# A change to a kernel

A Trainium2 kernel in raw Bass. Each change is traced through the code before it is run; then its result is given, and at the end why.

## The inputs

From the reference program:

~~~python
D_MODEL = 1024
BATCH = 1
SEQ = 256
DEPTH = 1
MIX_WIDTH = D_MODEL
HEAD_DIM = 64
ATTN_WIDTH = MIX_WIDTH // 2
N_ATTN_HEADS = ATTN_WIDTH // HEAD_DIM
CONV_WIDTH = MIX_WIDTH - ATTN_WIDTH
CONV_GROUPS = 8
CONV_KERNEL = 31
MOBA_BLOCK = 256
MOBA_TOPK = 3
Q_CHUNK = 32
N_BUCKETS = 32
MAX_DISTANCE = 1024
FFN_HIDDEN = 2816
FFN_CONV = 3
EPS = 1e-6
NEG = -1e30
kernel_name = "hymba_moba_conformer_convffn_adaln"
_drawn_inputs = setup_inputs
def setup_inputs(seed: int = 0) -> dict:
    key = jax.random.key(seed)
    ks = jax.random.split(key, 20)
    D, F = D_MODEL, FFN_HIDDEN
    n_in = 3 * ATTN_WIDTH + 2 * CONV_WIDTH
    nrm = jax.random.normal
    f32 = jnp.float32
    return {
        "x": nrm(ks[0], (BATCH, SEQ, D), f32),
        "c": nrm(ks[1], (BATCH, D), f32),
        "rel_bias": 0.5 * nrm(ks[2], (N_ATTN_HEADS, N_BUCKETS), f32),
        "ada_w": 0.5 * D ** -0.5 * nrm(ks[3], (DEPTH, D, 6 * D), f32),
        "ada_b": 0.02 * nrm(ks[4], (DEPTH, 6 * D), f32),
        "norm1_g": 1.0 + 0.05 * nrm(ks[5], (DEPTH, D), f32),
        "w_in": D ** -0.5 * nrm(ks[6], (DEPTH, D, n_in), f32),
        "q_norm_g": 1.0 + 0.05 * nrm(ks[7], (DEPTH, HEAD_DIM), f32),
        "k_norm_g": 1.0 + 0.05 * nrm(ks[8], (DEPTH, HEAD_DIM), f32),
        "conv_dw_w": CONV_KERNEL ** -0.5 * nrm(ks[9], (DEPTH, CONV_KERNEL, CONV_WIDTH), f32),
        "conv_dw_b": 0.02 * nrm(ks[10], (DEPTH, CONV_WIDTH), f32),
        "conv_norm_g": 1.0 + 0.05 * nrm(ks[11], (DEPTH, CONV_WIDTH), f32),
        "conv_norm_b": 0.02 * nrm(ks[12], (DEPTH, CONV_WIDTH), f32),
        "w_out": MIX_WIDTH ** -0.5 * nrm(ks[13], (DEPTH, MIX_WIDTH, D), f32),
        "norm2_g": 1.0 + 0.05 * nrm(ks[14], (DEPTH, D), f32),
        "w_up": D ** -0.5 * nrm(ks[15], (DEPTH, D, 2 * F), f32),
        "ffn_dw_w": FFN_CONV ** -0.5 * nrm(ks[16], (DEPTH, FFN_CONV, 2 * F), f32),
        "ffn_dw_b": 0.02 * nrm(ks[17], (DEPTH, 2 * F), f32),
        "w_down": F ** -0.5 * nrm(ks[18], (DEPTH, F, D), f32),
    }
def setup_inputs(seed=0):
    import zlib
    import numpy as np
    out = dict(_drawn_inputs(seed))
    spreads = {}
    factors = {'rel_bias': 2.933,
     'ada_b': 2.775,
     'norm1_g': 6.585,
     'q_norm_g': 8.0,
     'k_norm_g': 8.0,
     'conv_dw_b': 8.0,
     'conv_norm_g': 7.189,
     'conv_norm_b': 29.733,
     'norm2_g': 3.757,
     'ffn_dw_b': 8.0}
    for name, (base, spread) in spreads.items():
        noise = np.random.default_rng([zlib.crc32(name.encode()), seed]).standard_normal(out[name].shape)
        drawn = base * np.exp(spread * noise) if base else spread * noise
        out[name] = __import__('jax').numpy.asarray(drawn.astype(out[name].dtype))
    for name, factor in factors.items():
        out[name] = (out[name] * factor).astype(out[name].dtype)
    return out
~~~

## The kernel

This version passes the check below. Parts that the changes do not touch are left out, as marked.

~~~python
import math
from contextlib import ExitStack
import numpy as np
import concourse.bass as bass
from concourse import mybir
D_MODEL, SEQ = 1024, 256
HEADS, HEAD_DIM = 8, 64
CONV_TAPS, FFN_TAPS = 31, 3
FFN_HIDDEN = 2816
N_BUCKETS, MAX_DISTANCE = 32, 1024
EPS, NEG = 1e-6, -1e30
P = 128
KT = D_MODEL // P
ST = SEQ // P
CT = D_MODEL // 2 // P
FT = FFN_HIDDEN // P
SLOT = 2048
# ... lines 18 to 23 left out
ADA_AFTER = {("conv", 2): 1, ("conv", 3): 1, ("qk", 0): 1, ("qk", 1): 1, ("qk", 2): 1, ("qk", 3): 2}
# ... lines 25 to 27 left out
STREAM = [("ada", 0), ("conv", 0), ("ada", 1), ("ada", 2), ("conv", 1),
          ("ada", 3), ("ada", 4), ("ada", 5), ("ada", 6), ("ada", 7), ("conv", 2)]
_ada = KT
for _s in [("conv", j) for j in range(FIRST, CT)] + [("qk", j) for j in range(CT)] + [("v", 0), ("v", 1)]:
    if _s not in STREAM:
        STREAM.append(_s)
    for _ in range(ADA_AFTER.get(_s, 0)):
        STREAM.append(("ada", _ada))
        _ada += 1
ADA_LATE = range(_ada, 3 * KT)
# ... lines 38 to 49 stand in the diff
for _name, _n in [("c", KT), ("norm1_g", KT), ("norm2_g", KT), ("sh1_b", KT), ("sc1_b", KT), ("sh2_b", KT),
                  ("sc2_b", KT), ("conv_w", CT * CONV_TAPS), ("conv_b", CT), ("gn_g", CT), ("gn_b", CT),
# ... lines 52 to 67 left out
def hymba_layer(nc, stream, x_t, x_rows, cols_in, ada_b_gates, rel_bias, out):
# ... lines 69 to 71 left out
    gate_rows = nc.dram_tensor("gate_rows", [2, 512], f32, kind="Internal").ap()
    ctx = ExitStack()
    with ctx:
        def sb(name, shape, dt=f32):
            return ctx.enter_context(nc.sbuf_tensor(name, shape, dt))
        def sem(name):
            return ctx.enter_context(nc.semaphore(name))
        bank = [ctx.enter_context(nc.psum_tensor(f"bank{i}", [P, 512], f32)) for i in range(8)]
        raw = sb("raw", [P, RAW, SLOT])
# ... lines 81 to 87 left out
        gate = sb("gate", [P, 2, D_MODEL])
        cols = sb("cols", [P, N_COLS])
        silu_c = sb("silu_c", [P, KT])
        gates_b = sb("gates_b", [P, 512])
        mod_rows = sb("mod_rows", [P, 512])
        scale = sb("scale", [P, 2, KT])
        shift = sb("shift", [P, 2, KT])
        rms = sb("rms", [P, SEQ])
        rinv = sb("rinv", [P, SEQ])
        ident = sb("ident", [P, P])
        ones = sb("ones", [P, P])
# ... lines 99 to 104 left out
        bias_rows = sb("bias_rows", [HEADS, 384])
        bias = sb("bias", [P, HEADS, SEQ])
# ... lines 107 to 112 stand in the diff
        qk_sq = gate[:, :, :].rearrange("p i (a b) -> p (i a) b", a=2)
        qk_rows = mod_rows
# ... lines 115 to 119 left out
        v = gate[:, 1, :].rearrange("p (t n) -> p t n", t=ST)
# ... lines 121 to 126 left out
        g1 = sb("g1", [P, KT])
# ... lines 128 to 140 left out
        raw_ready = [sem(f"raw_ready{i}") for i in range(RAW)]
        cols_ready, xt_left, xt_right, x_again = (sem(s) for s in ("cols_ready", "xt_left", "xt_right", "x_again"))
        gates_b_ready, table_ready, table_negated = sem("gates_b_ready"), sem("table_ready"), sem("table_negated")
        rows_filled, rows_stored, bias_ready = sem("rows_filled"), sem("rows_stored"), sem("bias_ready")
        norm1_copied, norm1_turned, norm1_read, norm1_scale = (
            sem(s) for s in ("norm1_copied", "norm1_turned", "norm1_read", "norm1_scale"))
        qk_rs_hi, gn_rs_hi, groups_ready = sem("qk_rs_hi"), sem("gn_rs_hi"), sem("groups_ready")
        pool_step, ones_ready, consts_ready = sem("pool_step"), sem("ones_ready"), sem("consts_ready")
        ada_used, w_used = sem("ada_used"), sem("w_used")
        lo_pool, lo_shared = sem("lo_pool"), sem("lo_shared")
        hi_piece, lo_piece = sem("hi_piece"), sem("lo_piece")
        hi_done, lo_done = sem("hi_done"), sem("lo_done")
        silu_c_ready, xsq_left, xsq_right, ssq_ready, rms_ready = (
            sem(s) for s in ("silu_c_ready", "xsq_left", "xsq_right", "ssq_ready", "rms_ready"))
        mod_rows_ready, mod_cols_ready = sem("mod_rows_ready"), sem("mod_cols_ready")
# ... lines 156 to 161 stand in the diff
        qk_raw, qk_sq_ready, qk_ssq, qk_rows_out, qk_rows_turned, qk_std, qk_inverted, qk_turned, qk_rs, qk_bc, qk_normed = (
            sem(s) for s in ("qk_raw", "qk_sq_ready", "qk_ssq", "qk_rows_out", "qk_rows_turned", "qk_std", "qk_inverted", "qk_turned", "qk_rs", "qk_bc", "qk_normed"))
        v_ready, rinv_ready, xhat_ready, mixed = sem("v_ready"), sem("rinv_ready"), sem("xhat_ready"), sem("mixed")
        scores, biased, exped, inverted, weighed, turned, turned_copied, attended, att_hi, att_lo = (
            sem(s) for s in ("scores", "biased", "exped", "inverted", "weighed", "turned", "turned_copied", "attended",
                             "att_hi", "att_lo"))
        gn_mean, gn_centred, gn_sq, gn_ssq, gn_rows_out, gn_rows_turned, gn_std, gn_inverted, gn_turned, gn_rs, gn_bc, gn_scaled, gn_silu, mix_hi, mix_lo = (
            sem(s) for s in ("gn_mean", "gn_centred", "gn_sq", "gn_ssq", "gn_rows_out", "gn_rows_turned", "gn_std", "gn_inverted", "gn_turned", "gn_rs", "gn_bc", "gn_scaled",
                             "gn_silu", "mix_hi", "mix_lo"))
        x2_cols, x2_sq, x2_sum, x2_ssq, x2_std, x2_rs, x2_diag, x2_diag_act, x2_bc, x2_scaled, xn2_hi, xn2_lo, x2_turned, x2_rows = (
            sem(s) for s in ("x2_cols", "x2_sq", "x2_sum", "x2_ssq", "x2_std", "x2_rs", "x2_diag", "x2_diag_act", "x2_bc", "x2_scaled",
                             "xn2_hi", "xn2_lo", "x2_turned", "x2_rows"))
        tap2, tap1, tap0, gated, hidden, hid_hi_ready, hid_lo_ready, down_done = (
            sem(s) for s in ("tap2", "tap1", "tap0", "gated", "hidden", "hid_hi_ready", "hid_lo_ready", "down_done"))
        out_part, out_ready, out_left, stored = sem("out_part"), sem("out_ready"), sem("out_left"), sem("stored")
        def col(name, i=0):
            a, _ = COLS[name]
            return cols[:, a + i:a + i + 1]
        def cols_of(name):
            a, n = COLS[name]
            return cols[:, a:a + n]
# ... lines 183 to 190 stand in the diff
            else:
                eng.wait_ge(lo_done, DVE_LOW.index(m) + 1)
# ... lines 193 to 197 left out
        ROWS = [(0, P, P), (P, 384, 0)]
        GN_BANK = (6, 3)
# ... lines 200 to 205 stand in the diff
        block = ctx.enter_context(nc.Block())
        @block.sync
        def _(sp):
# ... lines 209 to 241 stand in the diff
            sp.wait_ge(out_left, 1)
            sp.dma_start(out[ST - 1, :, 512:768], out_rows[:, 2 * ST - 1, 0:256]).then_inc(stored, 16)
            sp.wait_ge(stored, 16 * (2 * ST + 1))
        @block.gpsimd
        def _(pool):
# ... lines 247 to 252 left out
            nc.gpsimd.memset(ones[:, :], 1.0).then_inc(ones_ready, 1)
# ... lines 254 to 299 left out
            def gn_square(g):
                pool.wait_ge(gn_centred, g + 1)
                for c in (2 * g, 2 * g + 1):
                    nc.gpsimd.tensor_tensor(xmod[:, c, :], conv[:, c, :], conv[:, c, :], ALU.mult).then_inc(gn_sq, 1)
# ... lines 304 to 310 left out
            for n in range(1, 4):
                pool.wait_ge(x2_sq, n + 1)
# ... lines 313 to 318 stand in the diff
                                    ALU.add).then_inc(out_left, 1)
        @block.scalar
        def _(act):
            def split_hi(m):
                if m >= len(SPLIT):
                    return
                arrived(act, *SPLIT[m])
                if m >= PARTS:
                    act.wait_ge(w_used, m - PARTS + 1)
                nc.scalar.activation(w_hi[:, m % PARTS, :], slot(*SPLIT[m]), ACT.Copy).then_inc(hi_done, 1)
# ... lines 329 to 333 left out
            nc.scalar.activation(silu_c[:, :], cols_of("c"), ACT.Silu).then_inc(silu_c_ready, 1)
            nc.scalar.activation(spare[:, 1:2], eps[:, :], ACT.Sqrt)
            act.wait_ge(consts_ready, 1)
            nc.scalar.activation(from_group[:, :, :], groups, ACT.Copy).then_inc(groups_ready, 1)
            act.wait_ge(table_ready, 16)
            nc.scalar.activation(table_neg[:, :], table[:, :], ACT.Copy, scale=-1.0).then_inc(table_negated, 1)
# ... lines 340 to 381 left out
            def after(m):
                kind, i = SPLIT[m]
# ... lines 384 to 408 left out
            def turn_copy(h):
# ... lines 410 to 412 left out
                nc.scalar.activation(prob_t[:, h % 2, :], bank[h % 2][:, 0:384], ACT.Copy).then_inc(turned_copied, 1)
            def att_hi_part(j):
                act.wait_ge(attended, j + 1)
                nc.scalar.activation(act_hi[:, j, :], bank[5][:, 0:SEQ], ACT.Copy).then_inc(att_hi, 1)
            def gn_rows():
                act.wait_ge(gn_ssq, 1)
                nc.scalar.activation(qk_rows[:, 0:SEQ], bank[6][:, 0:SEQ], ACT.Copy).then_inc(gn_rows_out, 1)
            def gn_deviation():
                act.wait_ge(gn_rows_turned, 1)
                by_group = bank[6][:, SEQ:].rearrange("p (t j r) -> p t j r", t=ST, j=CT)[:, :, :, 0:2]
                nc.scalar.activation(gn_stat[:, :].rearrange("p (t j r) -> p t j r", t=ST, j=CT), by_group,
                                     ACT.Sqrt, scale=1.0 / 64, bias=eps[:, :]).then_inc(gn_std, 1)
            def g1_out():
                act.wait_ge(gates_turned, 1)
# ... lines 427 to 440 stand in the diff
            for p in range(PAIRS):
# ... lines 442 to 445 left out
                if p == 0:
                    act.wait_ge(w_used, SP_AT["v", 1] + 1)
                    for t in range(ST):
                        nc.scalar.activation(v[:, t, :], bank[4 + t][:, :], ACT.Copy).then_inc(v_ready, 1)
                elif p == 3:
                    nc.scalar.activation(spare[:, 0:1], eps[:, :], ACT.Silu)
                turn_copy(2 * p)
                turn_copy(2 * p + 1)
                if p == 0:
                    g1_out()
                elif p == 1:
                    mod_rows_out()
                    split_hi(SP_AT["out", 1])
                elif p == 2:
                    split_hi(SP_AT["out", 2])
# ... lines 461 to 463 left out
            split_hi(SP_AT["up", 0])
            nc.scalar.activation(half2[:, 0:1], eps[:, :], ACT.Sqrt)
            split_hi(SP_AT["up", 1])
# ... lines 467 to 473 left out
            nc.scalar.activation(diag[:, 1, :], ident[:, :], ACT.Copy, scale=rinv2[:, 1:2]).then_inc(x2_diag_act, 1)
            for k in range(KT):
                act.wait_ge(x2_scaled, k + 1)
                nc.scalar.activation(act_hi[:, k, :], xmod[:, k, :], ACT.Identity, bias=shift[:, 1, k:k + 1]).then_inc(xn2_hi, 1)
# ... lines 478 to 481 left out
            def tap_two(t):
# ... lines 483 to 485 left out
                for g in range(2):
                    nc.scalar.activation(ug[:, t % 2, g, :], bank[UP_BANK[t % 2][g]][:, 0:SEQ], ACT.Identity,
                                         scale=col("ffn_w", (g * FT + t) * FFN_TAPS + 2),
# ... lines 489 to 497 left out
            m0 = SP_AT["up", 0]
# ... lines 499 to 510 left out
        def _(dve):
# ... lines 512 to 541 left out
            def norm1_columns(k):
                dve.wait_ge(norm1_turned, k + 1)
                columns = bank[6 + k % 2]
                nc.vector.tensor_tensor(shift[:, 0, k:k + 1], columns[:, 2 * k:2 * k + 1], col("sh1_b", k), ALU.add)
                nc.vector.tensor_tensor(scale[:, 0, k:k + 1], columns[:, 2 * k + 1:2 * k + 2], col("sc1_b", k),
                                        ALU.add).then_inc(norm1_read, 1)
                dve.wait_ge(norm1_read, k + 1)
# ... lines 549 to 565 stand in the diff
                dve.wait_ge(xhat_ready, k + 1)
                nc.vector.tensor_scalar(xmod[:, k, :], xt[:, k, :], scale[:, 0, k:k + 1], shift[:, 0, k:k + 1],
                                        ALU.mult, ALU.add).then_inc(xn_full, 1)
# ... lines 569 to 572 left out
                elif k == 2:
                    split_lo_first(1)
                elif k == KT - 1:
                    split_lo(FIRST)
            done_taps, glus = [0], [0]
            def taps(n):
                for n_tap in range(done_taps[0], min(done_taps[0] + n, len(TAPS))):
# ... lines 580 to 587 left out
                    to = conv_sum(j) if i < CONV_TAPS - 1 else conv[:, j, :]
# ... lines 589 to 591 left out
            def after(m):
                kind, j = SPLIT[m]
# ... lines 594 to 611 left out
            def gn_scale():
                dve.wait_ge(gn_sq, CT)
                for j in range(CT):
                    dve.wait_ge(gn_bc, j // 2 + 1)
                    half = slice((j % 2) * SEQ, (j % 2) * SEQ + SEQ)
                    nc.vector.scalar_tensor_tensor(conv[:, j, :], conv[:, j, :], col("gn_g", j),
                                                   bank[GN_BANK[j // 2]][:, half], ALU.mult, ALU.mult).then_inc(gn_scaled, 1)
            def mix_parts():
                for j in range(CT):
                    dve.wait_ge(gn_silu, j + 1)
                    nc.vector.tensor_copy(act_hi[:, CT + j, :], xmod[:, CT + j, :]).then_inc(mix_hi, 1)
# ... lines 623 to 626 left out
            def qk_normalise(j):
                dve.wait_ge(qk_bc, j + 1)
                dve.wait_ge(qk_raw, j + 1)
                for part, gain in enumerate((q_gain[:, :], col("k_g"))):
                    cut = slice(part * SEQ, (part + 1) * SEQ)
                    nc.vector.scalar_tensor_tensor(qk[:, j, cut], qk[:, j, cut], gain, bank[j % 2][:, cut], ALU.mult,
                                                   ALU.mult).then_inc(qk_normed, 1)
# ... lines 634 to 637 left out
            nc.vector.tensor_copy(rstd_hi[:, :], bank[6][0:16, SEQ:2 * SEQ]).then_inc(qk_rs_hi, 1)
            dve.wait_ge(qk_rs_hi, 1)
# ... lines 640 to 648 stand in the diff
            qk_normalise(2)
            qk_normalise(3)
            def add_bias(h):
# ... lines 652 to 654 left out
                for t, (a, b, c) in enumerate(ROWS):
                    n = 2 * h + t
                    nc.vector.tensor_tensor_reduce(prob[:, h % 2, a:b], bank[h % 2][:, a:b], bias[:, h, SEQ - 1 - c::-1],
                                                   1.0, -2 * NEG, ALU.add, ALU.min, npeak[:, n:n + 1]).then_inc(biased, 1)
# ... lines 659 to 681 left out
            for p in range(PAIRS):
# ... lines 683 to 686 left out
                weigh(2 * p)
                if p >= 1:
# ... lines 689 to 698 stand in the diff
                dve.wait_ge(mixed, n // 2 + 1 if n < 6 else n - 2)
                nc.vector.scalar_tensor_tensor(xt[:, n, :], out_sum(n), g1[:, n:n + 1], xt[:, n, :], ALU.mult,
                                               ALU.add).then_inc(x2_cols, 1)
            for n in range(KT):
                x2_column(n)
            m, cut = SP_AT["up", 1], slice(0, SHARED_K * 2 * P)
            dve.wait_ge(hi_done, m + 1)
            arrived(dve, "up", 1)
            dve.wait_ge(w_used, m - PARTS + 1)
            nc.vector.tensor_tensor(w_lo[:, m % PARTS, cut], slot("up", 1)[:, cut], w_hi[:, m % PARTS, cut].bitcast(f32),
# ... lines 709 to 712 left out
            nc.vector.tensor_scalar(diag[:, 0, :], ident[:, :], rinv2[:, 0:1], None, ALU.mult).then_inc(x2_diag, 1)
            def xn2_scaled(k):
                dve.wait_ge(x2_bc, 1)
                nc.vector.scalar_tensor_tensor(xmod[:, k, :], xt[:, k, :], scale[:, 1, k:k + 1], bank[5][:, SEQ:2 * SEQ],
                                               ALU.mult, ALU.mult).then_inc(x2_scaled, 1)
# ... lines 718 to 728 left out
            nc.vector.tensor_tensor(w_lo[:, m % PARTS, cut], slot("up", 1)[:, cut], w_hi[:, m % PARTS, cut].bitcast(f32),
                                    ALU.subtract).then_inc(lo_done, 1)
            def earlier_taps(t):
                for g in range(2):
                    dve.wait_ge(tap2, 2 * t + g + 1)
                    nc.vector.scalar_tensor_tensor(ug[:, t % 2, g, 1:], bank[UP_BANK[t % 2][g]][:, 0:SEQ - 1],
                                                   col("ffn_w", (g * FT + t) * FFN_TAPS + 1), ug[:, t % 2, g, 1:],
                                                   ALU.mult, ALU.add).then_inc(tap1, 1)
                for g in range(2):
                    dve.wait_ge(tap1, 2 * t + g + 1)
                    nc.vector.scalar_tensor_tensor(ug[:, t % 2, g, 2:], bank[UP_BANK[t % 2][g]][:, 0:SEQ - 2],
                                                   col("ffn_w", (g * FT + t) * FFN_TAPS), ug[:, t % 2, g, 2:],
                                                   ALU.mult, ALU.add).then_inc(tap0, 1)
            def gate_hidden(t):
# ... lines 743 to 745 left out
                nc.vector.tensor_tensor(hid[:, t % 2, :], ug[:, t % 2, 0, :], silu_g[:, t % 2, :],
                                        ALU.mult).then_inc(hidden, 1)
            def hid_low(t):
                dve.wait_ge(hid_hi_ready, t + 1)
                if t >= 4:
                    dve.wait_ge(w_used, SP_AT["down", t // 2 - 2] + 1)
                nc.vector.tensor_tensor(hid_lo[:, t % 4, :], hid[:, t % 2, :], hid_hi[:, t % 4, :].bitcast(f32),
                                        ALU.subtract).then_inc(hid_lo_ready, 1)
            m0 = SP_AT["up", 0]
            for m in range(m0, len(SPLIT)):
# ... lines 756 to 762 stand in the diff
            dve.wait_ge(gate2_ready, 32)
            dve.wait_ge(x2_rows, 2 * ST)
            for i in range(2 * ST - 1):
                half = slice((i % 2) * 512, (i % 2) * 512 + 512)
# ... lines 767 to 769 left out
                nc.vector.tensor_tensor(tmp[:, i % 2, :], bank[i][:, :], gate[:, 0, half], ALU.mult).then_inc(out_part, 1)
                dve.wait_ge(out_part, i + 1)
                nc.vector.tensor_tensor(out_rows[:, i, :], xr[:, i // 2, half], tmp[:, i % 2, :], ALU.add).then_inc(out_ready, 1)
            dve.wait_ge(down_done, 2 * ST)
            dve.wait_ge(out_ready, 2)
            for a in (0, 256):
                nc.vector.tensor_tensor(tmp[:, 1, a:a + 256], bank[2 * ST - 1][:, a:a + 256], gate[:, 0, 512 + a:768 + a],
                                        ALU.mult).then_inc(out_part, 1)
            dve.wait_ge(out_part, 2 * ST + 1)
            nc.vector.tensor_tensor(out_rows[:, 2 * ST - 1, 256:], xr[:, ST - 1, 768:], tmp[:, 1, 256:],
                                    ALU.add).then_inc(out_ready, 1)
        @block.tensor
        def _(pe):
# ... lines 783 to 790 left out
            def acts(k, a, n):
                return act_hi[:, k, a:a + n], act_lo[:, k, a:a + n]
# ... lines 793 to 807 stand in the diff
                last.then_inc(mod_cols_ready, 1)
            def keep_clock(n, to):
                for _ in range(n):
                    nc.tensor.transpose(bank[to][:, 0:P], ident[:, :], ident[:, :])
            pe.wait_ge(ones_ready, 1)
            for _ in range(8):
                nc.tensor.matmul(bank[3][:, 0:P], ones[:, :], ones[:, :], start=True, stop=True)
            for k in range(KT):
                pe.wait_ge(xsq_left if k < KT // 2 else xsq_right, 1)
                last = nc.tensor.matmul(bank[7][:, 0:SEQ], ones[:, :], xmod[:, k, :], start=(k == 0), stop=(k == KT - 1))
# ... lines 818 to 882 left out
            def pair(m, to):
                for c in range(2):
                    for k in range(KT):
# ... lines 886 to 902 stand in the diff
                    pe.wait_ge(qk_sq_ready, j + 1)
                    last = nc.tensor.matmul(bank[6][32 * j:32 * j + 32, :], to_group[:, :], qk_sq[:, j, :],
                                            start=True, stop=True)
                last.then_inc(qk_ssq, 1)
# ... lines 907 to 920 left out
            def gn_means(g):
                pe.wait_ge(tap, PAIR_TAPS[g])
                for c in range(2):
                    last = nc.tensor.matmul(bank[GN_BANK[g]][:, c * SEQ:(c + 1) * SEQ], half_mean[:, :],
                                            conv[:, 2 * g + c, :], start=True, stop=True)
                last.then_inc(gn_mean, 1)
            for j in range(CT):
                m = SP_AT["qk", j]
                ready(m)
                if j < 2:
                    pe.wait_ge(glu_ready, CT - 1 + j)
# ... lines 932 to 938 stand in the diff
                pe.wait_ge(qk_rs, 1)
# ... lines 940 to 942 left out
                else:
                    pe.wait_ge(qk_sq_ready, CT)
# ... lines 945 to 975 left out
            def v_half(i, t, ks=range(KT // 2)):
                m = SP_AT["v", i]
                ready(m)
                for k in ks:
                    kk = i * KT // 2 + k
# ... lines 981 to 990 stand in the diff
                    pe.wait_ge(turned_copied, 2 * p)
                for t, (a, b, _) in enumerate(ROWS):
                    for e in range(2):
                        r = slice(64 * e, 64 * e + 64)
                        last = nc.tensor.matmul(bank[e][:, a:b], qk[r, p, t * P:(t + 1) * P], qk[r, p, SEQ:SEQ + b - a],
# ... lines 996 to 1002 left out
            def pair_values(p):
# ... lines 1004 to 1010 left out
                                                start=(block == 0), stop=(block == 1))
# ... lines 1012 to 1019 stand in the diff
                pe.wait_ge(hi_done, m + 1)
                for b in banks:
                    nc.tensor.matmul(bank[b][:, :], from_group[0:8, 7, :], w_hi[0:8, m % PARTS, 0:512], start=True, stop=False)
            def out_part(i, tiles=range(KT)):
                m, k = SP_AT["out", i // 2], OUT_TILES[i]
                ready(m)
                if k >= CT:
                    pe.wait_ge(mix_lo, k - CT + 1)
# ... lines 1028 to 1044 left out
            late_ada(1)
            gn_means(1)
            late_ada(1)
# ... lines 1048 to 1051 left out
            v_half(1, 1, (2, 3)).then_inc(w_used, 1)
            gn_rows_turn()
# ... lines 1054 to 1060 stand in the diff
            gn_spread()
# ... lines 1062 to 1074 stand in the diff
            head_turn(4)
            pe.wait_ge(mod_rows_ready, 2)
# ... lines 1077 to 1092 left out
            pe.wait_ge(mix_lo, CT)
# ... lines 1094 to 1104 left out
            def turn_x2(tiles):
                for n in tiles:
                    for t in range(ST):
                        last = nc.tensor.transpose(bank[2 * t + n // 4][:, (n % 4) * P:(n % 4 + 1) * P],
                                                   xt[:, n, t * P:(t + 1) * P], ident[:, :])
                return last
            last_products(range(KT - 1))
            pe.wait_ge(att_lo, CT)
            nc.tensor.matmul(bank[5][:, 0:2 * ST], ones[:, :], to_group[:, 2:2 + 2 * ST], start=True, stop=False)
# ... lines 1114 to 1116 left out
            nc.tensor.transpose(bank[0][:, 0:P], ident[:, :], ident[:, :]).then_inc(w_used, 1)
            for n in range(4, KT):
# ... lines 1119 to 1125 stand in the diff
            nc.tensor.matmul(bank[5][:, SEQ:SEQ + P], ones[:, :], diag[:, 0, :], start=True, stop=True)
            pe.wait_ge(x2_diag_act, 1)
            nc.tensor.matmul(bank[5][:, SEQ + P:2 * SEQ], ones[:, :], diag[:, 1, :], start=True, stop=True).then_inc(x2_bc, 1)
            turn_x2(range(4, KT)).then_inc(x2_turned, 1)
            def up_first():
                m = SP_AT["up", 0]
# ... lines 1132 to 1142 left out
            def up_second():
# ... lines 1144 to 1147 left out
                for g in range(2):
                    for k in range(KT):
                        if g == 0 and k == SHARED_K:
                            ready(m)
                        last = product(bank[UP_BANK[1][g]][:, 0:SEQ], weights(m, k * 2 * P + g * P, P),
                                       acts(k, 0, SEQ), k == 0, k == KT - 1)
                last.then_inc(w_used, 1)
            def up(t):
# ... lines 1156 to 1168 stand in the diff
                pe.wait_ge(hid_lo_ready, 2 * i + 2)
                pe.wait_ge(hid_hi_ready, 2 * i + 2)
                order = [(f, b) for f in range(2) for b in range(2 * ST)] if i < FT // 2 - 1 else \
                        [(f, b) for b in range(2 * ST) for f in range(2)]
                for f, b in order:
# ... lines 1174 to 1176 left out
                    last = product(bank[b][:, :], h, weights(m, f * D_MODEL + n * 512, 512),
# ... lines 1178 to 1186 left out
def _layout(x, c, rel_bias, ada_w, ada_b, norm1_g, w_in, q_norm_g, k_norm_g, conv_dw_w, conv_dw_b, conv_norm_g,
# ... lines 1188 to 1195 left out
    ada = a["ada_w"][0].reshape(KT, P, 12, 512)
# ... lines 1197 to 1219 left out
    stream = np.stack([slots[s] for s in STREAM])
# ... lines 1221 to 1240 left out
def kernel(**inputs):
# ... lines 1242 to 1245 left out
    for name, a in _layout(**inputs).items():
        a = np.ascontiguousarray(a)
        arrays[f"in_{name}"] = a
        args.append(nc.dram_tensor(f"in_{name}", a.shape, mybir.dt.from_np(a.dtype), kind="ExternalInput").ap())
# ... lines 1250 to 1253 left out
~~~

## The check

Each version is built for the chip and then run in the instruction-level simulator with its race detector on. The run must end, and the outputs must be finite and agree with the reference within bounds. A version can fail by a data race, a semaphore race, a deadlock, NaN or inf, wrong values, a read of memory that it has not written, or a refusal by the build. The simulator fills memory that was never written with NaN and refuses most reads of bytes that still belong to an earlier tile.

## Change 1, to the kernel above

~~~diff
--- before.py
+++ after.py
@@ -38,12 +38,30 @@
 STREAM += [("ada", n) for n in ADA_LATE[:5]] + [("out", 0)] + [("ada", n) for n in ADA_LATE[5:]]
 STREAM += [("out", j) for j in range(1, 4)] + UP_DOWN
 OUT_TILES = list(range(KT))
+def loads():
+    late = [("first_half", k) for k in range(KT)] + [("scale2", i) for i in range(KT // 2)]
+    order = []
+    for kind, i in STREAM:
+        if kind == "ada" and i >= KT:
+            if late:
+                order.append(late.pop(0))
+            continue
+        if kind == "down" and 2 <= i < 2 + KT // 2:
+            order.append(("gate2", i - 2))
+        order.append((kind, i))
+    return order
+LOADS = loads()
+ROWS_USED = {x: n for n, x in enumerate(x for x in LOADS if x[0] in ("ada", "first_half", "scale2"))}
 SPLIT = [x for x in STREAM if x[0] != "ada"]
-AT = {x: n for n, x in enumerate(STREAM)}
+FROM = {x: n for n, x in enumerate(STREAM)}
+AT = {x: n for n, x in enumerate(LOADS)}
 SP_AT = {x: m for m, x in enumerate(SPLIT)}
 POOL_LOW = range(SP_AT["conv", 3], SP_AT["up", 1])
 DVE_LOW = [m for m in range(len(SPLIT)) if m not in POOL_LOW]
 RAW, PARTS = 6, 3
+HALVES = ("first_half", "scale2", "gate2")
+ARRIVED = {x: 16 * sum(2 if y[0] in HALVES else 1 for y in LOADS[n % RAW:n + 1:RAW]) for x, n in AT.items()}
+G2_SUM_AT = 6
 PIECE = SLOT // 4
 COLS = {}
 _at = 0
@@ -107,6 +125,8 @@
         glu_gate = sb("glu_gate", [P, 2, SEQ])
         glu = sb("glu", [P, CT, SEQ + CONV_TAPS - 1])
         conv = sb("conv", [P, CT, SEQ])
+        gate_rows1 = glu_gate[:, :, :].rearrange("p i s -> p (i s)")
+        g2_part = conv[:, :, :].rearrange("p t s -> p (t s)")
         gn_stat = sb("gn_stat", [P, ST * 8])
         gn_inv = sb("gn_inv", [P, ST * 8])
         qk = sb("qk", [P, CT, 2 * SEQ])
@@ -156,6 +176,7 @@
         mod_cols_read = sem("mod_cols_read")
         gates_turned, g1_ready, gates_stored, gate2_ready = (
             sem(s) for s in ("gates_turned", "g1_ready", "gates_stored", "gate2_ready"))
+        sh2_rows, g2_step, g2_summed, g2_rows = (sem(s) for s in ("sh2_rows", "g2_step", "g2_summed", "g2_rows"))
         xn_full, xn_hi, xn_lo, xn_lo_pool = (sem(s) for s in ("xn_full", "xn_hi", "xn_lo", "xn_lo_pool"))
         sig_ready, glu_ready = sem("sig_ready"), sem("glu_ready")
         first_tap, tap = sem("first_tap"), sem("tap")
@@ -183,8 +204,7 @@
         def slot(kind, i):
             return raw[:, AT[kind, i] % RAW, :]
         def arrived(eng, kind, i):
-            n = AT[kind, i]
-            eng.wait_ge(raw_ready[n % RAW], 16 * (n // RAW + 1))
+            eng.wait_ge(raw_ready[AT[kind, i] % RAW], ARRIVED[kind, i])
         def low_made(eng, m):
             if m in POOL_LOW:
                 eng.wait_ge(lo_pool, POOL_LOW.index(m) + 1)
@@ -200,6 +220,7 @@
         OUT_AT = ((4, 0), (4, 1), (3, 0), (3, 1), (2, 0), (2, 1), (7, 0), (6, 0))
         UP_BANK = ((4, 7), (5, 6))
         PAIRS = HEADS // 2
+        TURN_BANK = 0
         def out_sum(n):
             b, half = OUT_AT[n]
             return bank[b][:, half * SEQ:half * SEQ + SEQ]
@@ -209,33 +230,37 @@
             sp.dma_start(xt[:, 0:KT // 2, :], x_t[:, 0:KT // 2, :]).then_inc(xt_left, 16)
             sp.dma_start(xt[:, KT // 2:, :], x_t[:, KT // 2:, :]).then_inc(xt_right, 16)
             sp.dma_start(cols[:, :], cols_in).then_inc(cols_ready, 16)
-            for n, (kind, i) in enumerate(STREAM):
+            for n, (kind, i) in enumerate(LOADS):
                 if n >= RAW:
-                    k0, i0 = STREAM[n - RAW]
-                    if k0 == "ada":
-                        sp.wait_ge(ada_used, i0 + 1)
+                    k0, i0 = LOADS[n - RAW]
+                    if k0 == "gate2":
+                        sp.wait_ge(g2_step, 2 * i0 + 2)
+                    elif (k0, i0) in ROWS_USED:
+                        sp.wait_ge(ada_used, ROWS_USED[k0, i0] + 1)
                     else:
                         low_made(sp, SP_AT[k0, i0])
-                sp.dma_start(raw[:, n % RAW, :], stream[n]).then_inc(raw_ready[n % RAW], 16)
+                if kind == "first_half":
+                    halves = [(FROM["ada", KT + i], 0), (FROM["ada", 2 * KT + i], 0)]
+                elif kind == "scale2":
+                    halves = [(FROM["ada", 2 * KT + 2 * i + h], 1) for h in range(2)]
+                elif kind == "gate2":
+                    halves = [(FROM["ada", KT + 2 * i + h], 1) for h in range(2)]
+                else:
+                    halves = []
+                    sp.dma_start(raw[:, n % RAW, :], stream[FROM[kind, i]]).then_inc(raw_ready[n % RAW], 16)
+                for to, (row, half) in enumerate(halves):
+                    sp.dma_start(raw[:, n % RAW, to * D_MODEL:(to + 1) * D_MODEL],
+                                 stream[row, :, half * D_MODEL:(half + 1) * D_MODEL]).then_inc(raw_ready[n % RAW], 16)
                 if (kind, i) == ("v", 1):
                     sp.wait_ge(rows_stored, 16)
                     sp.dma_start(bias[:, :, :], bass.AP(toeplitz_rows.tensor, 0, [[1, P], [384, HEADS], [1, SEQ]])
                                  ).then_inc(bias_ready, 16)
                 if (kind, i) == ("qk", 3):
                     sp.dma_start(gates_b[:, :], ada_b_gates).then_inc(gates_b_ready, 16)
-                if (kind, i) == ("out", 2):
-                    sp.wait_ge(mod_rows_ready, 1)
-                    sp.dma_start(gate_rows, gates_b[64:97:32, :]).then_inc(gates_stored, 16)
                 if (kind, i) == ("up", 0):
                     sp.wait_ge(xn_full, KT)
                     sp.wait_ge(xn_hi, KT)
                     sp.dma_start(xt[:, :, :], x_t).then_inc(x_again, 16)
-                if (kind, i) == ("up", 3):
-                    sp.wait_ge(gates_stored, 16)
-                    sp.wait_ge(qk_ssq, 1)
-                    for n in range(2):
-                        sp.dma_start(gate[:, 0, n * 512:n * 512 + 512], bass.AP(gate_rows.tensor, 512 * n, [[0, P], [1, 512]])
-                                     ).then_inc(gate2_ready, 16)
             for i in range(2 * ST - 1):
                 sp.wait_ge(out_ready, i + 1)
                 sp.dma_start(out[i // 2, :, (i % 2) * 512:(i % 2) * 512 + 512], out_rows[:, i, :]).then_inc(stored, 16)
@@ -313,6 +338,13 @@
                 if n >= 2:
                     pool.wait_ge(x2_sum, n - 1)
                 nc.gpsimd.tensor_tensor(xmod[:, 0, :], xmod[:, 0, :], xmod[:, n, :], ALU.add).then_inc(x2_sum, 1)
+            pool.wait_ge(g2_rows, 1)
+            pool.dma_start(gate_rows, gates_b[64:97:32, :]).then_inc(gates_stored, 16)
+            pool.wait_ge(gates_stored, 16)
+            pool.wait_ge(qk_ssq, 1)
+            for n in range(2):
+                pool.dma_start(gate[:, 0, n * 512:n * 512 + 512], bass.AP(gate_rows.tensor, 512 * n, [[0, P], [1, 512]])
+                               ).then_inc(gate2_ready, 16)
             pool.wait_ge(x2_rows, 2 * ST)
             pool.wait_ge(out_part, 2 * ST)
             nc.gpsimd.tensor_tensor(out_rows[:, 2 * ST - 1, 0:256], xr[:, ST - 1, 512:768], tmp[:, 1, 0:256],
@@ -427,14 +459,19 @@
                 nc.scalar.activation(g1[:, :].rearrange("p (q j) -> p q j", q=2),
                                      bank[2][:, :].rearrange("p (j q r) -> p q j r", j=4, q=4)[:, 0:2, :, 0],
                                      ACT.Copy).then_inc(g1_ready, 1)
+            def sh2_rows_out():
+                act.wait_ge(ada_used, 2 * KT)
+                act.wait_ge(glu_ready, CT)
+                nc.scalar.activation(gate_rows1[64:, :], bank[2][64:, :], ACT.Copy).then_inc(sh2_rows, 1)
             def mod_rows_out():
-                act.wait_ge(ada_used, 3 * KT)
+                act.wait_ge(ada_used, 2 * KT + KT // 2)
                 nc.scalar.activation(mod_rows[:, :], bank[7][:, :], ACT.Copy).then_inc(mod_rows_ready, 1)
             def gn_swish():
                 for j in range(CT):
                     act.wait_ge(gn_scaled, j + 1)
                     nc.scalar.activation(xmod[:, CT + j, :], conv[:, j, :], ACT.Silu, bias=col("gn_b", j)).then_inc(gn_silu, 1)
             split_hi(SP_AT["out", 0])
+            sh2_rows_out()
             gn_rows()
             gn_deviation()
             nc.scalar.activation(half2[:, 0:1], eps[:, :], ACT.Exp)
@@ -549,17 +586,42 @@
                 nc.vector.scalar_tensor_tensor(scale[:, 0, k:k + 1], scale[:, 0, k:k + 1], 1.0, col("norm1_g", k), ALU.add,
                                                ALU.mult).then_inc(norm1_scale, 1)
                 dve.wait_ge(norm1_scale, k + 1)
-            def norm2_columns():
+            def shift2_columns():
+                dve.wait_ge(gates_turned, 1)
+                turned_rows = bank[2][:, :].rearrange("p (j q r) -> p q j r", j=4, q=4)
+                nc.vector.tensor_tensor(shift[:, 1, :].rearrange("p (q j) -> p q j", q=2), turned_rows[:, 2:4, :, 0],
+                                        cols_of("sh2_b").rearrange("p (q j) -> p q j", q=2), ALU.add).then_inc(mod_cols_read, 1)
+            def scale2_columns():
                 dve.wait_ge(mod_cols_ready, 1)
-                turned_rows = bank[0][:, :].rearrange("p (j q r) -> p q j r", j=4, q=4)
-                nc.vector.tensor_tensor(shift[:, 1, :].rearrange("p (q j) -> p q j", q=2), turned_rows[:, 0:2, :, 0],
-                                        cols_of("sh2_b").rearrange("p (q j) -> p q j", q=2), ALU.add)
-                nc.vector.tensor_tensor(scale[:, 1, :].rearrange("p (q j) -> p q j", q=2), turned_rows[:, 2:4, :, 0],
-                                        cols_of("sc2_b").rearrange("p (q j) -> p q j", q=2), ALU.add).then_inc(mod_cols_read, 1)
-                dve.wait_ge(mod_cols_read, 1)
+                turned_rows = bank[TURN_BANK][:, :].rearrange("p (j q r) -> p q j r", j=4, q=4)
+                scale2 = scale[:, 1, :].rearrange("p (q j) -> p q j", q=2)
+                nc.vector.tensor_tensor(scale2, turned_rows[:, 0:2, :, 0], cols_of("sc2_b").rearrange("p (q j) -> p q j", q=2),
+                                        ALU.add).then_inc(mod_cols_read, 1)
+                dve.wait_ge(mod_cols_read, 2)
+                nc.vector.tensor_tensor(scale2, turned_rows[:, 2:4, :, 0], scale2, ALU.add).then_inc(mod_cols_read, 1)
+                dve.wait_ge(mod_cols_read, 3)
                 nc.vector.scalar_tensor_tensor(scale[:, 1, :], scale[:, 1, :], 1.0, cols_of("norm2_g"), ALU.add,
                                                ALU.mult).then_inc(mod_cols_read, 1)
-                dve.wait_ge(mod_cols_read, 2)
+                dve.wait_ge(mod_cols_read, 4)
+            def g1_rows():
+                dve.wait_ge(ada_used, 2 * KT)
+                dve.wait_ge(gates_b_ready, 16)
+                nc.vector.tensor_tensor(gate_rows1[0:64, :], bank[2][0:64, :], gates_b[0:64, :], ALU.add).then_inc(mod_rows_ready, 1)
+            def g2_products(i):
+                arrived(dve, "gate2", i)
+                for h in range(2):
+                    k = 2 * i + h
+                    some = slot("gate2", i)[:, h * D_MODEL:(h + 1) * D_MODEL]
+                    if k == 0:
+                        dve.wait_ge(silu_c_ready, 1)
+                        nc.vector.tensor_scalar(g2_part, some, silu_c[:, k:k + 1], None, ALU.mult).then_inc(g2_step, 1)
+                    else:
+                        dve.wait_ge(g2_step, k)
+                        nc.vector.scalar_tensor_tensor(g2_part, some, silu_c[:, k:k + 1], g2_part, ALU.mult,
+                                                       ALU.add).then_inc(g2_step, 1)
+            def g2_rows_out():
+                dve.wait_ge(g2_summed, 1)
+                nc.vector.tensor_tensor(gates_b[64:, :], bank[UP_BANK[0][0]][64:, :], gates_b[64:, :], ALU.add).then_inc(g2_rows, 1)
             for k in range(KT):
                 nc.vector.tensor_tensor(xt[:, k, :], xt[:, k, :], rinv[:, :], ALU.mult).then_inc(xhat_ready, 1)
                 norm1_columns(k)
@@ -640,9 +702,7 @@
             nc.vector.tensor_tensor(rstd_lo[:, :], bank[6][0:16, SEQ:2 * SEQ], rstd_hi[:, :].bitcast(f32),
                                     ALU.subtract).then_inc(qk_rs, 1)
             taps(len(TAPS))
-            dve.wait_ge(ada_used, 2 * KT)
-            dve.wait_ge(gates_b_ready, 16)
-            nc.vector.tensor_tensor(gates_b[:, :], bank[2][:, :], gates_b[:, :], ALU.add).then_inc(mod_rows_ready, 1)
+            g1_rows()
             qk_normalise(0)
             qk_normalise(1)
             gn_centre(1)
@@ -689,10 +749,11 @@
                     att_lo_part(p - 1)
                 weigh(2 * p + 1)
                 if p == 0:
+                    shift2_columns()
                     gn_scale()
             mix_parts()
             att_lo_part(PAIRS - 1)
-            norm2_columns()
+            scale2_columns()
             dve.wait_ge(x_again, 16)
             dve.wait_ge(g1_ready, 1)
             def x2_column(n):
@@ -756,7 +817,11 @@
                 done = m > m0 and SPLIT[m - 1][0] == "up"
                 if done:
                     earlier_taps(SPLIT[m - 1][1])
+                if m > m0 and SPLIT[m - 1] == ("down", G2_SUM_AT):
+                    g2_rows_out()
                 split_lo(m + 2)
+                if m > m0 and SPLIT[m - 1][0] == "down" and 1 <= SPLIT[m - 1][1] <= KT // 2:
+                    g2_products(SPLIT[m - 1][1] - 1)
                 if done:
                     gate_hidden(SPLIT[m - 1][1])
                     hid_low(SPLIT[m - 1][1])
@@ -793,15 +858,21 @@
             def ready(m):
                 low_made(pe, m)
                 pe.wait_ge(hi_done, m + 1)
-            def ada(n, to):
-                arrived(pe, "ada", n)
-                k = n % KT
-                if n == 2 * KT:
+            def late_row(kind, i):
+                arrived(pe, kind, i)
+                to = bank[2] if kind == "first_half" else bank[7]
+                if (kind, i) == ("scale2", 0):
                     pe.wait_ge(tap, PAIR_TAPS[0])
                 for q in range(4):
-                    last = nc.tensor.matmul(bank[to][32 * q:32 * q + 32, :], silu_c[:, k:k + 1].to_broadcast([P, 32]),
-                                            slot("ada", n)[:, 512 * q:512 * q + 512], start=(k == 0), stop=(k == KT - 1))
+                    k = i if kind == "first_half" else 2 * i + q // 2
+                    last = nc.tensor.matmul(to[32 * q:32 * q + 32, :], silu_c[:, k:k + 1].to_broadcast([P, 32]),
+                                            slot(kind, i)[:, 512 * q:512 * q + 512], start=(i == 0),
+                                            stop=(i == (KT if kind == "first_half" else KT // 2) - 1))
                 last.then_inc(ada_used, 1)
+            late_rows = [x for x in LOADS if x[0] in ("first_half", "scale2")]
+            def late_ada(n):
+                for _ in range(n):
+                    late_row(*late_rows.pop(0))
             def turn_mod_rows(to):
                 for j in range(4):
                     last = nc.tensor.transpose(bank[to][:, j * P:(j + 1) * P], mod_rows[:, j * P:(j + 1) * P], ident[:, :])
@@ -886,17 +957,12 @@
                         last = product(bank[to][:, c * SEQ:(c + 1) * SEQ], weights(m, k * 2 * P + c * P, P),
                                        acts(k, 0, SEQ), k == 0, k == KT - 1)
                 last.then_inc(w_used, 1)
-            ada_at = [KT]
-            def later_ada(after):
-                for _ in range(ADA_AFTER.get(after, 0)):
-                    ada(ada_at[0], 2)
-                    ada_at[0] += 1
             for j in range(FIRST, CT):
                 m = SP_AT["conv", j]
                 ready(m)
                 pe.wait_ge(glu_ready, j - 1)
                 pair(m, j % 2)
-                later_ada(("conv", j))
+                late_ada(ADA_AFTER.get(("conv", j), 0))
             def qk_squares():
                 pe.wait_ge(gn_centred, 1)
                 for j in range(CT):
@@ -932,7 +998,7 @@
                 else:
                     pe.wait_ge(qk_sq_ready, j - 1)
                 pair(m, j % 2)
-                later_ada(("qk", j))
+                late_ada(ADA_AFTER.get(("qk", j), 0))
                 if j == 2:
                     gn_means(0)
             def qk_spread(j):
@@ -981,10 +1047,6 @@
                     last = product(bank[4 + t][:, :], acts(kk, t * P, P), weights(m, k * 512, 512),
                                    kk == 0, kk == KT - 1)
                 return last
-            def late_ada(n):
-                for _ in range(n):
-                    ada(ada_at[0], 2 if ada_at[0] < 2 * KT else 7)
-                    ada_at[0] += 1
             def pair_scores(p):
                 pe.wait_ge(qk_normed, 2 * CT if p == 0 else 2 * (p + 1))
                 if p >= 1:
@@ -1012,8 +1074,9 @@
                 last.then_inc(attended, 1)
             def turn_gates():
                 pe.wait_ge(mod_rows_ready, 1)
+                pe.wait_ge(sh2_rows, 1)
                 for j in range(4):
-                    last = nc.tensor.transpose(bank[2][:, j * P:(j + 1) * P], gates_b[:, j * P:(j + 1) * P], ident[:, :])
+                    last = nc.tensor.transpose(bank[2][:, j * P:(j + 1) * P], gate_rows1[:, j * P:(j + 1) * P], ident[:, :])
                 last.then_inc(gates_turned, 1)
             def clear_sums(banks):
                 m = SP_AT["out", 0]
@@ -1054,7 +1117,6 @@
             pair_scores(0)
             late_ada(1)
             gn_turn()
-            late_ada(1)
             head_turn(0)
             turn_gates()
             head_turn(1)
@@ -1062,13 +1124,12 @@
             pair_scores(1)
             pe.wait_ge(v_ready, ST)
             pair_values(0)
-            late_ada(2)
             head_turn(2)
-            late_ada(1)
             head_turn(3)
             pair_scores(2)
             pair_values(1)
             pe.wait_ge(g1_ready, 1)
+            pe.wait_ge(mod_cols_read, 1)
             pe.wait_ge(gn_scaled, CT)
             clear_sums((4, 2, 3))
             out_part(0, range(4))
@@ -1119,7 +1180,7 @@
                 pe.wait_ge(x2_sq, n + 1)
                 last = x2_squares(n)
             last.then_inc(x2_ssq, 1)
-            pe.wait_ge(mod_cols_read, 2)
+            pe.wait_ge(mod_cols_read, 3)
             pe.wait_ge(x2_cols, KT)
             turn_x2(range(4))
             pe.wait_ge(x2_diag, 1)
@@ -1156,13 +1217,24 @@
                 m = SP_AT["up", t]
                 ready(m)
                 pe.wait_ge(tap0, 2 * (t - 1))
+                if t == 2 * G2_SUM_AT + 4:
+                    pe.wait_ge(g2_rows, 1)
                 for g in range(2):
                     for k in range(KT):
                         last = product(bank[UP_BANK[t % 2][g]][:, 0:SEQ], weights(m, k * 2 * P + g * P, P),
                                        acts(k, 0, SEQ), k == 0, k == KT - 1)
                 last.then_inc(w_used, 1)
+            def g2_sum():
+                pe.wait_ge(g2_step, KT)
+                pe.wait_ge(tap0, 2 * (2 * G2_SUM_AT + 3))
+                for q in range(2):
+                    last = nc.tensor.matmul(bank[UP_BANK[0][0]][64 + 32 * q:96 + 32 * q, :], ones[:, 0:32],
+                                            g2_part[:, 512 * q:512 * q + 512], start=True, stop=True)
+                last.then_inc(g2_summed, 1)
             def down(i):
                 m = SP_AT["down", i]
+                if i == G2_SUM_AT:
+                    g2_sum()
                 ready(m)
                 if i == 0:
                     pe.wait_ge(x2_rows, 2 * ST)
~~~

### Trace

1. Hunks, in order.
- `loads()` builds `LOADS`; `FROM`, `AT`, `ROWS_USED`, `ARRIVED`, `G2_SUM_AT = 6` follow.
- `gate_rows1` views `glu_gate` as [128, 512]; `g2_part` views `conv` as [128, 1024].
- Semaphores `sh2_rows`, `g2_step`, `g2_summed`, `g2_rows` are added; `arrived` uses `ARRIVED`.
- `TURN_BANK = 0`. SP issues half-slot DMAs; the gate2 row trips through DRAM move to Pool.
- ACT: `sh2_rows_out`; `mod_rows_out` now waits for 20.
- DVE: `shift2_columns`, `scale2_columns`, `g1_rows`, `g2_products`, `g2_rows_out`.
- PE: `late_row`, fewer `late_ada` calls, `g2_sum` in bank 4, changed waits.

2. Load order. `_ada` starts at 8; two conv entries and the qk entries place ada 8..14 (2+1+1+1+2=7), taking `FIRST` as 2 (its line is left out). `ADA_LATE` is 15..23. `late` holds 8+4=12 rows, so ada 8..15 become first_half 0..7, 16..19 become scale2 0..3, and 20..23 vanish from `LOADS`. `FROM` still indexes the full `STREAM`, which `np.stack` follows.

3. Do the PE calls number 12? Seven follow conv/qk. The old code needed 9 more; printed calls were 1+1+1+1+2+1=7, so two are unseen. The new printed calls are 3, plus 2 makes 5, and 7+5=12. `ROWS_USED` gives first_half 7 index 15 and scale2 3 index 19, so waits `2 * KT`=16 and `2 * KT + KT // 2`=20 fit.

4. Contents. Formerly the second third had gate1 in q0,1 and gate2 in q2,3; the last third had shift2 then scale2. First_half i takes half 0 of rows 8+i and 16+i: gate1 and shift2 for k=i. Scale2 i takes half 1 of rows 16+2i+h, and `k = 2 * i + q // 2` matches. Bank 7 then holds even-k sums in q0,1 and odd-k sums in q2,3; `scale2_columns` adds both, then applies 1.0 and the gain. Start is set at i=0 in all four quadrants, each its own zero region.

5. Slot counts. `ARRIVED` sums 32 for a halved load and 16 otherwise over every load of that slot up to n. Could a later load fill the count? The next load of that slot is issued only after the previous occupant's release, so the full count means both halves landed, as the Trainium skill's DMA page demands of multiples of 16.

6. SP tail: first_half 7, scale2 0..3, out 0, out 1: out 1 reuses first_half 7's slot and waits `ada_used` 16. up 0 waits for scale2 2, up 1 for scale2 3, up 2 for out 0's low part. The xt reload still carries both `xn_full` and `xn_hi` waits.

7. gate2 loads against DVE. The definition of `UP_DOWN` is left out; the constants fit up 2i+2, up 2i+3, down i. Then gate2 0 reuses down 0's slot. DVE after down 1 makes the low part of down 2, then runs `g2_products(0)`. The load six later is up 10, waiting `g2_step` 2; DVE first needs up 10 at iteration up 9, after those products. The last: gate2 3 is consumed after down 4, giving step 8, which equals 2*3+2.

8. `g2_part` over `conv`. Pool squares were awaited by `gn_sq`, ACT's Silu reads by `mix_parts` through `gn_silu`. Each accumulation waits `g2_step` k before reading the previous result. Whether another buffer aliases `conv` stands in left-out lines.

9. `g2_sum`. It waits `g2_step` 8 and `tap0` 30, tiles 0..14. Bank 4 serves even t, so tile 14 is finished; up 16 waits `g2_rows`. Does this cycle? DVE reaches `g2_rows_out` when the preceding item is down 6, before `split_lo(m + 2)`, having done the taps of 14 and products. PE sums first inside down 6. No cycle. Outputs are 32 rows at partitions 64 and 96, 512 fp32 columns: one bank, legal column tiles. `gates_b[64:, :]` adds the bias at matching partitions.

10. Pool: `g2_rows`, store, `gates_stored` 16, `qk_ssq`, two loads, `gate2_ready` 32 awaited by DVE. The DRAM write/read order is closed by the full count. `qk_ssq` protects the `qk_sq` alias as SP's removed wait did. Pool's later `x2_rows` and `out_part` waits do not feed these.

11. `gate_rows1`. ACT writes 64.. after `glu_ready` 4; DVE writes 0..63 after `taps(len(TAPS))`, after its glus. PE waits `mod_rows_ready` 1 and `sh2_rows` 1. Could ACT's `mod_rows_out` provide that 1? ACT passes `g1_out`, which needs `gates_turned`, before it, so no. All 128 rows are written.

12. Bank 2, first pair: DVE reads 0..63 and ACT 64..127 with no mutual order. The Trainium skill's PSUM page measures different quadrants of one bank as clean.

13. Bank 2, second pair: ACT `g1_out` and DVE `shift2_columns` both read all partitions after `gates_turned`. Is there an order? None is printed. The skill's PSUM page counts even two simultaneous reads as a collision. In time: `turn_gates` precedes `head_turn(1)`. DVE reads directly after `weigh(1)`, only 8 elements per partition; ACT first needs the turn of head 1 and `turn_copy(1)` before its read. The windows are apart unless `gates_turned` is late, and it precedes head 1's turn on PE. No bytes are written by either. A residual exposure remains.

14. Reuse of bank 2: `clear_sums` waits `g1_ready` and `mod_cols_read` 1, covering both readers. Bank 0: `scale2_columns` reads at counts 2 and 3; PE waits 3 before `turn_x2`. DVE waits 4 before using scale, and ACT's shift use follows `x2_scaled`.

15. Shapes: `turned_rows[:, 2:4, :, 0]` is [128, 2, 4], equal to shift and bias views; channel q*512+j*128+p is column 4q+j. Each DVE instruction takes one PSUM tensor. `mod_rows` aliases `qk_rows`, but `gn_deviation` waited `gn_rows_turned` before ACT rewrites it.

16. Weighing: counts, slots and values close. No certain fault appears. The riskiest new access is the unordered pair of bank 2 reads, separated by ACT's `turn_copy(1)` ahead of `g1_out()`, with overwriting closed by `pe.wait_ge(mod_cols_read, 1)`. A pass is forecast; the fallback would be a bank conflict.

Verdict before the run: it passes the check (chance of passing: 77 in 100).

### Result

The version failed with a data race.

~~~text
PsumBankConflict: PSUM bank conflict (core 0): Activation READ(bank2) and the earlier DVE READ(bank2) both use PSUM bank 2, partitions 0-31, and nothing orders them: the earlier instruction is DVE instruction #207 and engine Activation is only synchronized with DVE instructions through #206.
Prior Instruction I-1403 : DVE TensorTensor wait:S[gates_turned]>=1 out=[dt.float32@shift_set+8:[[16, 128], [1, 8]]] in=[dt.float32@bank2_set+64:[[512, 128], [32, 2], [128, 4]], dt.float32@cols_set+40:[[370, 128], [1, 8]]] op=AluOpType.add  update:S[mod_cols_read]++1
Current Instruction I-589 : ACT Activation wait:S[gates_turned]>=1 out=[dt.float32@g1_set:[[8, 128], [1, 8]]] in=[dt.float32@bank2_set:[[512, 128], [32, 2], [128, 4]], 0, 1, 0] func=ActivationFunctionType.Copy  update:S[g1_ready]++1
~~~

## Trying a fix

Step 13 found this fault. DVE I-1403, instruction #207, is the first read in `shift2_columns`; Activation I-589 is `g1_out`, ordered only through #206. Both wait only for `gates_turned`. The repair must order them; ACT reads later, so it waits for `mod_cols_read` 1.

~~~diff
--- before.py
+++ after.py
@@ -457,4 +457,5 @@
             def g1_out():
                 act.wait_ge(gates_turned, 1)
+                act.wait_ge(mod_cols_read, 1)
                 nc.scalar.activation(g1[:, :].rearrange("p (q j) -> p q j", q=2),
                                      bank[2][:, :].rearrange("p (j q r) -> p q j r", j=4, q=4)[:, 0:2, :, 0],
~~~

The DVE increment comes from the bank 2 read itself, so ACT reads after it completes. DVE reaches `shift2_columns` right after `weigh(1)`, which `turn_copy(1)` already needs, so no cycle appears. The second `mod_cols_read` increment follows ACT's `mod_rows_out` through PE, hence follows the new wait. The remaining risk is a fault hidden behind this one, such as an alias of `conv` under `g2_part`. Chance of passing: 86 in 100.

The patched version passed the check.

The run confirms that the new wait orders both reads of bank 2 and that no second fault shows; the patched version was not run on a chip. The patch cures the fault. It gives up only the freedom of ACT's read to start before DVE's has ended. That `turn_copy(1)` already needs `weigh(1)` rests on left-out lines and is likely. No other printed place needs the same mend.

## Why change 1 failed

The Trainium skill's PSUM page decides the case: two engines must be kept apart per bank and quadrant, reads against reads included. Different columns do not help, since both operands span all 128 partitions. By that page, if the reads overlap on a chip, it raises `PSUM_COLLISION` and the readers mostly get wrong data. How often they would overlap is not run. Before the change, `norm2_columns()` read bank 0, so `g1_out()` was the only printed reader of that transpose.

The trace in hindsight. Step 13 went wrong. It found the exact pair, wrote "None is printed" about their order, and cited that simultaneous reads collide. It then closed on timing: "The windows are apart unless `gates_turned` is late". Durations were assumed to act as an order.

PE's order of `turn_gates()` before `head_turn(1)` puts `gates_turned` ahead of ACT's read. It says nothing of when DVE's read ends. "No bytes are written by either" is no defence for a bank conflict.

Step 16 repeated this. `pe.wait_ge(mod_cols_read, 1)` protects the bank from PE's overwrite, not from ACT's read; the patched version puts a wait on the same count into `g1_out()`. Step 13 had ranked the missing order as a residual exposure, and step 16 wrote "No certain fault appears", though the check runs a race detector.

Step 12's clean verdict stands: its two accesses use different quadrants. The recounts in steps 2, 3, 5, 6, 7, 9 and 14 hold.

To carry over. When a change gives a PSUM bank a second reading engine, look for an order made by semaphores, directly or through other engines, between the two readers on each shared quadrant, even if their columns differ and nothing is written. Expected timing does not replace it, and neither does a later wait that guards the overwrite.
